# A change to a kernel

A Trainium2 kernel in raw Bass. Each change is traced through the code before it is run; then its result is given, and at the end why.

## The inputs

From the reference program:

~~~python
D_MODEL = 1024
BATCH = 1
SEQ = 256
DEPTH = 2
N_MIXERS = 2
N_GLA_LAYERS = (DEPTH + 1) // 2
N_DIFF_LAYERS = DEPTH // 2
RMS_EPS = 1e-6
GLA_HEADS = 4
GLA_DK = D_MODEL // 2 // GLA_HEADS
GLA_DV = D_MODEL // GLA_HEADS
GLA_GATE_RANK = 16
GLA_TAU = 16.0
GLA_CHUNK = 64
GLA_QK = GLA_HEADS * GLA_DK
GLA_V = GLA_HEADS * GLA_DV
GLA_IN = 2 * GLA_QK + 2 * GLA_V + GLA_GATE_RANK
DIFF_HEADS = D_MODEL // 128
DIFF_DH = 64
DIFF_DV = 2 * DIFF_DH
DIFF_QK = 2 * DIFF_HEADS * DIFF_DH
DIFF_VW = DIFF_HEADS * DIFF_DV
DIFF_IN = 2 * DIFF_QK + DIFF_VW
ROPE_DIMS = DIFF_DH // 4
ROPE_THETA = 500000.0
Q_BLOCK = 128
PEER_HEADS = 8
PEER_NKEYS = 128
PEER_N_EXPERTS = PEER_NKEYS * PEER_NKEYS
PEER_DKEY = 128
PEER_TOPK = 16
PEER_TOKEN_BLOCK = 128
kernel_name = "hybrid_gla_diffattn_peer"
_drawn_inputs = setup_inputs
def setup_inputs(seed: int = 0) -> dict:
    key = jax.random.key(seed)
    ks = jax.random.split(key, 24)
    f32 = jnp.float32
    D = D_MODEL
    def nrm(k, shape, scale):
        return jax.random.normal(k, shape, f32) * scale
    x = jax.random.normal(ks[0], (BATCH, SEQ, D), f32)
    positions = jnp.broadcast_to(jnp.arange(SEQ, dtype=jnp.int32)[None, :], (BATCH, SEQ))
    return {
        "x": x,
        "positions": positions,
        "norm_mix": 1.0 + nrm(ks[1], (DEPTH, D), 0.02),
        "norm_ffn": 1.0 + nrm(ks[2], (DEPTH, D), 0.02),
        "norm_final": 1.0 + nrm(ks[3], (D,), 0.02),
        "gla_w_in": nrm(ks[4], (N_GLA_LAYERS, D, GLA_IN), D ** -0.5),
        "gla_w_gate_up": nrm(ks[5], (N_GLA_LAYERS, GLA_GATE_RANK, GLA_QK), GLA_GATE_RANK ** -0.5),
        "gla_b_gate": nrm(ks[6], (N_GLA_LAYERS, GLA_QK), 0.1),
        "gla_norm": 1.0 + nrm(ks[7], (N_GLA_LAYERS, GLA_HEADS, GLA_DV), 0.02),
        "gla_w_out": nrm(ks[8], (N_GLA_LAYERS, GLA_V, D), GLA_V ** -0.5),
        "diff_w_in": nrm(ks[9], (N_DIFF_LAYERS, D, DIFF_IN), D ** -0.5),
        "diff_lambda_q1": nrm(ks[10], (N_DIFF_LAYERS, DIFF_DH), 0.1),
        "diff_lambda_k1": nrm(ks[11], (N_DIFF_LAYERS, DIFF_DH), 0.1),
        "diff_lambda_q2": nrm(ks[12], (N_DIFF_LAYERS, DIFF_DH), 0.1),
        "diff_lambda_k2": nrm(ks[13], (N_DIFF_LAYERS, DIFF_DH), 0.1),
        "diff_norm": 1.0 + nrm(ks[14], (N_DIFF_LAYERS, DIFF_HEADS, DIFF_DV), 0.02),
        "diff_w_out": nrm(ks[15], (N_DIFF_LAYERS, DIFF_VW, D), DIFF_VW ** -0.5),
        "peer_w_query": nrm(ks[16], (DEPTH, D, PEER_HEADS * 2 * PEER_DKEY), D ** -0.5),
        "peer_sub_keys": nrm(ks[17], (DEPTH, PEER_HEADS, 2, PEER_NKEYS, PEER_DKEY), PEER_DKEY ** -0.5),
        "peer_u": nrm(ks[18], (DEPTH, PEER_N_EXPERTS, D), D ** -0.5),
        "peer_v": nrm(ks[19], (DEPTH, PEER_N_EXPERTS, D), PEER_HEADS ** -0.5),
    }
def setup_inputs(seed=0):
    import zlib
    import numpy as np
    out = dict(_drawn_inputs(seed))
    spreads = {}
    factors = {'norm_final': 3.006, 'diff_lambda_q1': 6.422, 'diff_norm': 3.406}
    for name, (base, spread) in spreads.items():
        noise = np.random.default_rng([zlib.crc32(name.encode()), seed]).standard_normal(out[name].shape)
        drawn = base * np.exp(spread * noise) if base else spread * noise
        out[name] = __import__('jax').numpy.asarray(drawn.astype(out[name].dtype))
    for name, factor in factors.items():
        out[name] = (out[name] * factor).astype(out[name].dtype)
    return out
~~~

## The kernel

This version passes the check below. Parts that the changes do not touch are left out, as marked.

~~~python
import math
from contextlib import ExitStack
import numpy as np
import concourse.bass as bass
from concourse import mybir
P = 128
D = 1024
KD = D // P
SEQ = 256
NT = SEQ // P
EPS = 1e-6
NEG = -3.0e38
BANK = 512
GH, GDK, GDV, GCH, GRANK, GTAU = 4, 128, 256, 64, 16, 16.0
NCH = SEQ // GCH
DH, DDH, DDV = 8, 64, 128
ROPE, THETA = 16, 500000.0
PH, NK, TOPK = 8, 128, 16
HP = 2 * PH
# ... lines 20 to 40 stand in the diff
ATT_T = IN_END[5] + TURN
NORM_O = ATT_T + DH * HEAD + 2
OUT_T = NORM_O + 3
OUT_END = [OUT_T + 1 + KD * IN_STEP * (b + 1) for b in range(2)]
FFN_T = OUT_END[1] + 1
# ... lines 46 to 89 stand in the diff
    ctx = ExitStack()
    with ctx:
        def sb(name, shape, dt=f32):
            return ctx.enter_context(nc.sbuf_tensor(name, shape, dt))
        sems = {}
        def S(name):
            if name not in sems:
                sems[name] = ctx.enter_context(nc.semaphore(name))
            return sems[name]
# ... lines 99 to 101 left out
        raw = sb("raw", [P, 4, D])
        ident = sb("ident", [P, P])
# ... lines 104 to 114 left out
        g_e3 = sb("g_e3", [P, D])
        work = sb("work", [P, 8 * D])
        bank_all = ctx.enter_context(nc.psum_tensor("banks", [P, 8 * BANK], f32))
        def bank(b, n=1):
            return bank_all[:, b * BANK:(b + n) * BANK]
        def ar(off, n):
            return arena[:, off:off + n]
        def unit_bank(kind, n):
            return 4 + (UNITS.index((kind, n)) + 1) % 4
# ... lines 124 to 150 stand in the diff
        @block.sync
        def _(sp):
            for m in range(NT):
                sp.dma_start(h[:, m, :], x[0, m * P:(m + 1) * P, :]).then_inc(S(f"x{m}_loaded"), 16)
            sp.wait_ge(S("small_loaded"), 16 * 5)
            for half, loaded in ((0, "win_top_loaded"), (1, "win_bottom_loaded")):
                k0 = half * KD // 2
                sp.dma_start(ar(k0 * 512, WBLK // 2).rearrange("p (k n) -> p k n", n=512),
                             gla_w_in[0].rearrange("(k p) n -> p k n", p=P)[:, k0:k0 + KD // 2, 0:512]
                             ).then_inc(S(loaded), 16)
# ... lines 161 to 169 stand in the diff
                             cols(peer_w_query[0], 512 * blk, 512 * blk + 512)).then_inc(S(f"wq_loaded{blk}"), 16)
# ... lines 171 to 178 stand in the diff
                for j in range(2 * blocks):
                    n = 24 * m + first + j
                    if n == 0:
                        sp.wait_ge(S("listed"), NT * LISTS)
                    elif n > 3:
                        sp.wait_ge(S("half_used"), n - 3)
# ... lines 185 to 192 left out
            sp.wait_ge(S("ffn1_rows"), NT)
            sp.dma_start(ar(A_GAIN, D), norm_final.rearrange("(a n) -> a n", a=1).broadcast_to([P, D])
                         ).then_inc(S("gfinal_loaded"), 16)
            for m in range(NT):
                sp.wait_ge(S("out_ready"), m + 1)
                sp.dma_start(out[0, m * P:(m + 1) * P, :], ar(A_FINAL + m * D, D)).then_inc(S("out_stored"), 16)
            sp.wait_ge(S("out_stored"), 16 * NT)
        @block.gpsimd
        def _(pool):
            pool.memset(ident[:], 0.0).then_inc(S("const0"), 1)
# ... lines 203 to 226 left out
            pool.affine_select(out=causal_add[:], in_=causal_add[:], compare_op=ALU.is_ge, fill=NEG,
                               base=0, pattern=[[-1, P]], channel_multiplier=1
# ... lines 229 to 279 stand in the diff
                        pe.wait_ge(S(f"hx{m}_ready"), 1)
                    for k in (2 * b, 2 * b + 1):
                        last = nc.tensor.transpose(
                            bank_all[:, k * SEQ + m * P:k * SEQ + (m + 1) * P],
                            ar(A_HX + m * D + k * P, P), ident[:])
                    if m:
                        last.then_inc(S("hx_transposed"), 1)
            def unit(kind, n):
                u = UNITS.index((kind, n))
                if u >= 4:
                    pe.wait_ge(S(f"{UNITS[u - 4][0]}_out"), UNITS[u - 4][1] + 1)
                return bank(unit_bank(kind, n))
# ... lines 292 to 304 left out
            def turned_heads(kind, n, beside=None):
# ... lines 306 to 308 left out
                dst = unit(kind, n)
# ... lines 310 to 319 left out
            def rows(kind, n, beside={}):
                m, half = n // 2, n % 2
                dst = unit(kind, n)
                if kind == "out":
                    w = work[:, half * WBLK:(half + 1) * WBLK]
                    loaded = f"wout_loaded{half}"
                else:
                    blk = {"v": 2, "r": 4}[kind] + half
                    w = ar(blk * WBLK, WBLK)
                    loaded = f"win_loaded{blk}"
                if m == 0:
                    pe.wait_ge(S(loaded), 16)
                for k in range(KD):
                    if kind == "out":
                        pe.wait_ge(S(("oT_low", "oT_high")[k // 4]), 4 * m + k % 4 + 1)
                    last = nc.tensor.matmul(dst, hnT[:, m, k, :], w[:, k * 512:(k + 1) * 512],
                                            start=(k == 0), stop=(k == KD - 1))
                    if k == KD - 1:
                        last.then_inc(S(f"{kind}_done"), 1)
                    if k in beside:
                        beside[k]()
            def gla_scores():
# ... lines 342 to 347 left out
                for m in range(NT):
# ... lines 349 to 352 left out
                    last.then_inc(S("aT_done"), 1)
            def gla_kv(n):
# ... lines 355 to 367 left out
                last.then_inc(S("kv_done"), 1)
            def gla_out(m):
# ... lines 370 to 385 left out
                last.then_inc(S("gla_o_done"), 1)
# ... lines 387 to 405 left out
            def query(m, b, beside=None):
                pe.wait_ge(S(f"wq_loaded{b}"), 16)
                pe.wait_ge(S("hn2T_ready"), 2 * m + 2)
                n = 4 * m + b
                dst = unit("query", n)
# ... lines 411 to 417 stand in the diff
                        last.then_inc(S("query_done"), 1)
                    if g == 0 and beside:
                        beside()
# ... lines 421 to 428 stand in the diff
                                            ar(A_KEYT + (4 * b + g) * P, P), start=True, stop=True)
                last.then_inc(S("scores_done"), 1)
            def expert_sum(n):
                tile = n // SLOTS
# ... lines 433 to 449 stand in the diff
            def block1(t, dst):
                nonlocal halves
# ... lines 452 to 461 left out
            def turn(src, b, done):
# ... lines 463 to 466 left out
            def diff(m, t):
                def scores(n):
# ... lines 469 to 496 left out
                first = m * DH
                for k in range(DH + 2):
# ... lines 499 to 501 left out
                    if k >= 2:
                        outputs(first + k - 2)
                    at(t + HEAD * k + 1)
                    if 1 <= k <= DH:
                        attn_transposes(first + k - 1)
            def layer1(m):
# ... lines 508 to 514 stand in the diff
                for b in range(6):
                    if b == 4:
                        at(t + IN_END[3])
                        pe.wait_ge(S("rope_ready"), 2 * m + 1)
                        turn(x1(X_Q), 6, "q_turned")
# ... lines 520 to 542 left out
                for b in range(4):
                    query1(m, b, t + Q_END[b] - 4 * KD * Q_STEP)
# ... lines 545 to 550 stand in the diff
                                            ar(A_KEYT1 + g * P, P), start=True, stop=True)
                last.then_inc(S("scores1_done"), 1)
            def query1(m, b, t):
                nonlocal halves
# ... lines 555 to 564 left out
                last.then_inc(S("half_used"), 2)
# ... lines 566 to 572 stand in the diff
            turned_heads("q", 0, gate)
# ... lines 574 to 578 left out
            rows("v", 1)
            rows("r", 0, {3: lambda: gla_kv(0), 5: lambda: gla_out(0)})
            rows("r", 1)
            rows("v", 2, {1: lambda: o_transposes(0)})
# ... lines 583 to 590 stand in the diff
            o_transposes(1)
# ... lines 592 to 598 stand in the diff
            query(1, 1, lambda: scores(1, 0))
            query(1, 2, lambda: scores(1, 1))
# ... lines 601 to 611 stand in the diff
            sl = S("small_loaded")
            for r0, src in ((0, norm_mix.rearrange("l (c p) -> (l c) p", p=P)),
                            (G_GLA, gla_norm[0].rearrange("h (c p) -> (h c) p", p=P)),
                            (G_DIFF, diff_norm[0]),
# ... lines 616 to 620 left out
            def root(n, width):
                act.wait_ge(S("mean_ready"), n)
                A(stat[:, ST_T:ST_T + width], stat[:, ST_V:ST_V + width], ACT.Sqrt).then_inc(S("root_ready"), 1)
            def hx_rows():
# ... lines 625 to 629 left out
                A(gains[:], bank(7)[:, 0:N_GAINS], ACT.Copy).then_inc(S("gains_ready"), 1)
                root(1, NT)
                act.wait_ge(S("scale_ready"), 1)
                A(ar(A_HX + D, D), h[:, 1, :], ACT.Copy, scale=stat[:, ST_Y + 1:ST_Y + 2]).then_inc(S("hx1_ready"), 1)
            def hx_turned():
                act.wait_ge(S("gains_ready"), 1)
                for k in (0, 1, 4, 5):
                    act.wait_ge(S("hx_transposed"), k // 2 + 1)
                    A(hnT[:, :, k, :], bank_all[:, k * SEQ:(k + 1) * SEQ].rearrange("p (m t) -> p m t", m=NT), ACT.Copy,
                      scale=gains[:, G_MIX + k:G_MIX + k + 1]).then_inc(S("hnT_act"), 1)
            def gate_low_out():
                act.wait_ge(S("gate_inner_done"), 1)
                A(gate_low, bank(4)[0:GRANK, 0:SEQ], ACT.Copy).then_inc(S("gate_low_ready"), 1)
            def unit_out(kind, n, dst, function=ACT.Copy, scale=1.0):
                act.wait_ge(S(f"{kind}_done"), n + 1)
                A(dst, bank(unit_bank(kind, n)), function, scale=scale).then_inc(S(f"{kind}_out"), 1)
# ... lines 646 to 649 left out
            def v_out(n):
                unit_out("v", n, ar(A_V + n * 512, 512))
            def r_out(n):
                unit_out("r", n, ar(A_R + n * 512, 512), ACT.Silu)
            def query_out(n):
# ... lines 655 to 662 stand in the diff
                if n >= 4:
                    act.wait_ge(S("listed"), n - 3)
                unit_out("scores", n, scores_of(n % 4))
            def gla_abs():
                act.wait_ge(S("z_ready"), 1)
                A(g_t, g_z, ACT.Abs).then_inc(S("act_chain"), 1)
            def gla_exp():
                act.wait_ge(S("act_chain"), 1)
                A(g_t, g_t, ACT.Exp, scale=-1.0).then_inc(S("act_chain"), 1)
            def gla_ln():
                act.wait_ge(S("act_chain"), 2)
                A(g_t, g_t, ACT.Ln, bias=1.0).then_inc(S("ln_ready"), 1)
            def gla_exps():
                act.wait_ge(S("x1_ready"), 1)
                A(g_e1, g_x, ACT.Exp, scale=1 / GTAU).then_inc(S("exps_ready"), 1)
                act.wait_ge(S("exps_ready"), 1)
                A(g_e2, g_x, ACT.Exp, scale=-1 / GTAU).then_inc(S("exps_ready"), 1)
                A(g_e3[:], g_cum, ACT.Exp, scale=1 / GTAU).then_inc(S("exps_ready"), 1)
                last_cum = g_cum.rearrange("p (g c) -> p g c", c=GCH)[:, :, GCH - 1]
                A(stat[:, ST_DEC:ST_DEC + GH * NCH], last_cum, ACT.Exp, scale=1 / GTAU).then_inc(S("exps_ready"), 1)
                act.wait_ge(S("x2_ready"), 1)
                A(g_e4, g_t, ACT.Exp, scale=1 / GTAU).then_inc(S("exps_ready"), 1)
            def gla_keys():
                act.wait_ge(S("kn_transposed"), 1)
                A(ar(A_KN, 1024), bank(2, 2), ACT.Copy).then_inc(S("kn_ready"), 1)
            def squared(m):
                return ar(A_HN + D, D) if m else raw[:, 0, :]
            def o_squares(m):
                act.wait_ge(S("gla_o_done"), m + 1)
# ... lines 692 to 699 left out
            def o_turned(m, ks):
                for k in ks:
                    act.wait_ge(S("o_transposed"), 2 * m + k // 4 + 1)
                    A(hnT[:, m, k, :], bank_all[:, k * P:(k + 1) * P], ACT.Copy,
                      scale=gains[:, G_GLA + k:G_GLA + k + 1]).then_inc(S(("oT_low", "oT_high")[k // 4]), 1)
            def squares2(m):
                act.wait_ge(S("out_out"), 2 * m + 2)
                A(squared(m), h[:, m, :], ACT.Square, accum_out=stat[:, ST_SS:ST_SS + 1]
                  ).then_inc(S("squares_summed"), 1)
                root(3 + 2 * m, 1)
            def hn2_turned(m, half):
                act.wait_ge(S("hn2_transposed"), 2 * m + half + 1)
                A(ar(A_HN + m * D + half * 512, 512), bank(2 + half), ACT.Copy).then_inc(S("hn2T_ready"), 1)
            def sincos():
                act.wait_ge(S("angles_ready"), 1)
                A(ar(A_RT, 64), ar(A_RT, 64), ACT.Sin).then_inc(S("sincos_ready"), 1)
# ... lines 716 to 754 stand in the diff
            def gained1(turned, m, b, gain, done):
                act.wait_ge(S(turned), m + 1)
                for k in range(KD):
                    last = A(x1(X_T, k * P, P), bank_all[:, b * BANK + k * P:b * BANK + (k + 1) * P], ACT.Copy,
                             scale=gains[:, gain + k:gain + k + 1])
# ... lines 760 to 774 left out
            def diff(m, t):
                w, first = (m + 1) * P, m * DH
# ... lines 777 to 787 left out
                act.wait_ge(S("diff_o_done"), first + DH)
# ... lines 789 to 793 left out
            def layer1(m):
# ... lines 795 to 809 left out
                A(ar(A_KT, DH * SEQ).rearrange("p (h k) -> p h k", k=SEQ)[:, :, m * P:(m + 1) * P],
                  bank(6, 2).rearrange("p (h k) -> p h k", k=P), ACT.Copy).then_inc(S("k_T"), 1)
# ... lines 812 to 827 left out
            def rows_copied():
                act.wait_ge(S("ffn1_rows"), NT)
                act.wait_ge(S("sc1_evicted"), 4 * NT)
                A(bank(6, 2), hrows[:, NT - 1, :], ACT.Copy).then_inc(S("rows_copied"), 1)
# ... lines 832 to 852 left out
            o_turned(0, range(KD // 2))
# ... lines 854 to 865 stand in the diff
            o_squares(1)
            o_root(1)
# ... lines 868 to 893 stand in the diff
            at(FINAL)
# ... lines 895 to 901 stand in the diff
        @block.vector
        def _(dve):
# ... lines 904 to 910 left out
            def rsqrt(ss, v, y, t, n, width, roots):
# ... lines 912 to 919 left out
                V.scalar_tensor_tensor(out=stat[:, y:y + n], in0=stat[:, t:t + n], scalar=1.5,
                                       in1=stat[:, y:y + n], op0=ALU.add, op1=ALU.mult).then_inc(S("scale_ready"), 1)
# ... lines 922 to 931 left out
            def hx_turned():
                dve.wait_ge(S("gains_ready"), 1)
                for k in (2, 3, 6, 7):
                    dve.wait_ge(S("hx_transposed"), k // 2 + 1)
                    V.tensor_scalar(hnT[:, :, k, :], bank_all[:, k * SEQ:(k + 1) * SEQ].rearrange("p (m t) -> p m t", m=NT),
                                    gains[:, G_MIX + k:G_MIX + k + 1], None, ALU.mult).then_inc(S("hnT_dve"), 1)
# ... lines 938 to 1074 left out
            def diff(m, t):
                w, first = (m + 1) * P, m * DH
# ... lines 1077 to 1133 left out
            def attended(m):
                t = BASE[m]
                diff(m, t + ATT_T)
                for b in range(2):
# ... lines 1138 to 1140 left out
                    V.tensor_tensor(hs, hs, bank(4 + b), ALU.add).then_inc(S("out1_added"), 1)
# ... lines 1142 to 1149 left out
            def step(ins):
                nonlocal steps
                steps += 1
                ins.then_inc(S("search_step"), 1)
# ... lines 1154 to 1179 stand in the diff
                        add_out(1, 1)
                    if ticks == HN2_T:
                        hn2_rows(1)
# ... lines 1183 to 1191 stand in the diff
            def search(tile, b):
                t = SEARCH[tile * LISTS + b]
# ... lines 1194 to 1200 stand in the diff
                    at(min(t + spent / FILL_NS, latest))
                def two_rounds(n, ns, src, top, idx):
# ... lines 1203 to 1215 left out
                if tile < NT:
                    dve.wait_ge(S("scores_out"), tile * LISTS + b + 1)
                    sc, cand, e = scores_of(b), ar(A_CAND, 2 * 256), ar(A_EQ, 2 * 256)
                else:
                    dve.wait_ge(S("sc1_evicted"), tile * LISTS - 7 + b)
# ... lines 1221 to 1236 left out
                g3 = ar(gg, LIST).rearrange("p (g k) -> p g k", k=TOPK)
# ... lines 1238 to 1263 left out
                V.tensor_tensor(places[:, first:first + LIST].bitcast(i32), ar(ij, LIST), ar(ij + LIST, LIST),
                                ALU.add).then_inc(S("listed"), 1)
            def settle(n):
                g3 = ar(A_GG + n * LIST % PICKS, LIST).rearrange("p (g k) -> p g k", k=TOPK)
                sm = A_SM
                dve.wait_ge(S("gate_exps"), n + 1)
                step(V.tensor_reduce(ar(sm, 2), g3, AX.X, ALU.add))
# ... lines 1271 to 1278 stand in the diff
                for half in range(2):
                    hs = h[:, m, half * 512:(half + 1) * 512]
                    V.tensor_tensor(hs, hs, bank(2 * m + half), ALU.add).then_inc(S("h_updated"), 1)
            def final(m):
# ... lines 1283 to 1286 left out
                V.scalar_tensor_tensor(out=ar(A_FINAL + m * D, D), in0=h[:, m, :], scalar=stat[:, ST_Y:ST_Y + 1],
                                       in1=ar(A_GAIN, D), op0=ALU.mult, op1=ALU.mult).then_inc(S("out_ready"), 1)
# ... lines 1289 to 1307 left out
            search(0, 1)
            search(0, 2)
# ... lines 1310 to 1320 stand in the diff
            turned(0, 0)
            turned(0, 1)
            attended(0)
            search(2, 0)
# ... lines 1325 to 1328 left out
            search(2, 3)
            turned(1, 1)
            attended(1)
            for b in range(LISTS):
# ... lines 1333 to 1344 stand in the diff
    import concourse.bacc as _bacc
    from concourse import mybir as _mybir
# ... lines 1347 to 1352 stand in the diff
        args.append(nc.dram_tensor(f"in_{name}_dram", a.shape, _mybir.dt.from_np(a.dtype), kind="ExternalInput").ap())
    for i, (shape, dtype) in enumerate(_OUTS):
        dt = _mybir.dt.from_np(_np.dtype(dtype))
        args.append(nc.dram_tensor(f"out_{i}_dram", shape, dt, kind="ExternalOutput").ap())
# ... lines 1357 to 1359 left out
~~~

## The check

Each version is built for the chip and then run in the instruction-level simulator with its race detector on. The run must end, and the outputs must be finite and agree with the reference within bounds. A version can fail by a data race, a semaphore race, a deadlock, NaN or inf, wrong values, a read of memory that it has not written, or a refusal by the build. The simulator fills memory that was never written with NaN and refuses most reads of bytes that still belong to an earlier tile.

## Change 1, to the kernel above

~~~diff
--- before.py
+++ after.py
@@ -20,21 +20,18 @@
 SLOTS = PH * TOPK
 PICKS = NT * SLOTS
 NEXP = NK * NK
-GRP = 8
-BUFS = 8
+DIAGS = 8
 LIST = 2 * TOPK
 LISTS = SLOTS // LIST
 TILES = 2 * NT
 ROWS = TILES * SLOTS
 FILL_NS = 1000
-V_FIRST = LAG = 16
-PLAN = ((0, 0, 0), (V_FIRST, V_FIRST, 0), (ROWS, ROWS, ROWS - LAG),
-        (ROWS + LAG // 2, ROWS, ROWS))
-TICKS = PLAN[-1][0]
 START = (0, 128, 256, 384)
-BASE = (148, 276)
-FINAL = 430
+BASE = (134, 262)
+FINAL = 398
 LANDED = 4
+AHEAD = 7
+TICKS = ROWS + LANDED + 4
 IN_T, IN_STEP, TURN = 5, 0.65, 1.5
 HEAD = 2
 IN_END = [IN_T + KD * IN_STEP * (b + 1) + (TURN if b > 3 else 0) for b in range(6)]
@@ -46,44 +43,58 @@
 Q_T, Q_STEP = FFN_T + 4.5, 0.16
 Q_END = [Q_T + 4 * KD * Q_STEP * (b + 1) for b in range(4)]
 SEARCH_T, PAIR_T = Q_END[0] + 3, 16
-SEARCH = [0, 6, 28, 50, 66, 82, 98, 114] + [t + SEARCH_T + PAIR_T * b for t in BASE for b in range(LISTS)]
+SEARCH = [0, 6, 28, 50, 66, 84, 100, 112] + [t + SEARCH_T + PAIR_T * b for t in BASE for b in range(LISTS)]
 SEARCH[10], SEARCH[11] = BASE[1] + 2, BASE[1] + IN_END[1] + 2
-GATE_LAG, SETTLE_FIRST, WEIGH_FIRST = 4, 12, 14
-ADD_T, HN2_T = (11, 15), 17
-QUERY_T, QUERY_TICKS = {3: 20, 4: 32, 5: 44, 6: 56, 7: 68}, 10
+GATE_LAG, SETTLE_FIRST = 4, 8
+ADD_T, HN2_T = (8, 10), 12
+QUERY_T, QUERY_TICKS = {2: 10, 3: 22, 4: 38, 5: 56, 6: 74, 7: 90}, 14
+TURN2_T = 16
+ANGLES_T = 112
 UNITS = (("q", 0), ("q", 1), ("k", 0), ("k", 1), ("v", 0), ("v", 1), ("r", 0), ("r", 1), ("v", 2), ("out", 0),
-         ("out", 1), ("v", 3), ("keys", 0), ("query", 0), ("scores", 0), ("keys", 1), ("keys", 2), ("keys", 3),
-         ("r", 2), ("r", 3), ("query", 1), ("scores", 1), ("out", 2), ("out", 3), ("query", 2),
+         ("out", 1), ("v", 3), ("query", 0), ("scores", 0), ("r", 2), ("r", 3), ("query", 1), ("scores", 1), ("out", 2), ("out", 3), ("query", 2),
          ("query", 3), ("scores", 2), ("query", 4), ("scores", 3), ("query", 5), ("scores", 4),
          ("query", 6), ("scores", 5), ("query", 7), ("scores", 6), ("scores", 7))
+def query_ticks(n):
+    return 4 if n == 2 else QUERY_TICKS
 def needed_at(n):
     return START[n // LISTS] + n % LISTS * LIST
-def placed(t, which):
-    if t < 0:
-        return 0
-    for a, b in zip(PLAN, PLAN[1:]):
-        if t < b[0]:
-            return a[which] + (b[which] - a[which]) * (t - a[0]) // (b[0] - a[0])
-    return ROWS
-def u_at(t):
-    return placed(t, 1)
-def v_at(t):
-    return placed(t, 2)
+def groups():
+    out, n = [], 0
+    while n < ROWS:
+        narrow = all(not b + ATT_T - 2 <= n + LANDED < b + NORM_O + 2 for b in BASE)
+        size = 2 if narrow or n % 4 else 4
+        out.append((n, size))
+        n += size
+    return out
+GROUPS = groups()
+SUM_T = [first + size + LANDED + j for first, size in GROUPS for j in range(size)]
 WBLK = KD * 512
 A_Q, A_K, A_V, A_R, A_HX, A_KEYT = 24576, 25600, 26624, 28672, 28672, 30720
 A_WQ = 8192
 A_AT, A_ST, A_KN = (2560, 0), (3072, 512, 1536), 4096
 A_QRY, A_SC = 2560, (3072, 3584, 0, 512)
 A_HN, A_CAND, A_EQ = 26624, 28672, 29184
-A_UROWS, A_VROWS = 4096, 8192
 A_TS, A_TI, A_TIF, A_BS, A_BP, A_PAF, A_IJ, A_SM, A_GG = 24576, 24832, 25088, 25344, 25472, 25600, 25856, 26112, 26128
 A_PA = A_TI
 A_HALF = (0, 2048, 16384, 18432)
-A_KEYN1, A_GAIN, A_RT, A_DV, A_KT, A_KEYT1, A_FINAL = 20480, 22528, 23552, 26624, 28672, 30720, 30720
+A_GAIN, A_RT, A_DV, A_KT, A_KEYT1, A_FINAL = 22528, 23552, 26624, 28672, 30720, 30720
+ROW = 2 * D
+EARLY = ("raw0", "raw1", 6144, 4096, "work0", "work1", "work2", "work3")
+LATE = (8192, 10240, 12288, 14336, 20480, "raw0", "raw1", 6144, 4096)
+def homes():
+    home, turn, before, last, used = [], [], [], {}, {}
+    for n in range(ROWS):
+        at = EARLY[n % len(EARLY)] if n < SLOTS else LATE[(n - SLOTS) % len(LATE)]
+        home.append(at)
+        turn.append(used.get(at, 0))
+        before.append(last.get(at, -1))
+        used[at], last[at] = used.get(at, 0) + 1, n
+    return home, turn, before
+HOME, TURNS, BEFORE = homes()
 def trunk_kernel(nc, x, positions, norm_mix, norm_ffn, norm_final,
                  gla_w_in, gla_w_gate_up, gla_b_gate, gla_norm, gla_w_out,
                  diff_w_in, lq1, lk1, lq2, lk2, diff_norm, diff_w_out,
-                 peer_w_query, peer_sub_keys, peer_u, peer_v, out):
+                 peer_w_query, peer_keys_t, peer_uv, out):
     f32, f32r, bf16 = mybir.dt.float32, mybir.dt.float32r, mybir.dt.bfloat16
     i32, u32 = mybir.dt.int32, mybir.dt.uint32
     ALU, ACT, AX = mybir.AluOpType, mybir.ActivationFunctionType, mybir.AxisListType
@@ -124,27 +135,30 @@
         G_MIX, G_GLA, G_DIFF, G_BG, N_GAINS = 0, 16, 24, 32, 36
         ST_SS, ST_V, ST_Y, ST_T, ST_DEC = 0, 8, 16, 24, 32
         words = hnT[:].rearrange("p m k t -> p (m k t)")
-        dots, acts, weights, places, diags = (words[:, o:o + n] for o, n in (
-            (0, PICKS), (PICKS, PICKS), (2 * PICKS, PICKS), (3 * PICKS, PICKS), (4 * PICKS, BUFS * P)))
+        dots, acts, weights, places = (words[:, k * PICKS:(k + 1) * PICKS] for k in range(4))
+        diags = g_e3
         def x1(unit, off=0, n=D):
             return work[:, unit * D + off:unit * D + off + n]
         X_HX, X_T, X_Q, X_K, X_QT, X_S, X_P, X_TMP = range(8)
         X_ATT, X_O, X_SQ, X_QRY, X_SC, X_CAND, X_EQ = X_HX, X_Q, X_K, X_Q, X_QT, X_P, X_HX
         def scores_of(b):
             return ar(A_SC[b], 512)
-        def u_rows(n):
-            n %= BUFS
-            if n < 4:
-                return raw[:, n, :]
-            return ar(A_UROWS + (n - 4) * D, D)
-        def v_rows(n):
-            if n < SLOTS:
-                return x1(n % BUFS)
-            return ar(A_VROWS + n % BUFS * D, D)
+        def pair(n):
+            at = HOME[n]
+            if at in ("raw0", "raw1"):
+                return raw[:].rearrange("p u d -> p (u d)")[:, int(at[3:]) * ROW:(int(at[3:]) + 1) * ROW]
+            if at in ("work0", "work1", "work2", "work3"):
+                return work[:, int(at[4:]) * ROW:(int(at[4:]) + 1) * ROW]
+            return ar(at, ROW)
+        def u_row(n):
+            return pair(n)[:, 0:D]
+        def v_row(n):
+            return pair(n)[:, D:ROW]
+        def wait_landed(engine, n):
+            engine.wait_ge(S(f"pair_loaded_{HOME[n]}"), 16 * (TURNS[n] + 1))
         g_z, g_t, g_cum, g_x = (raw[:, u, :] for u in range(4))
         g_e1, g_e4, g_e2 = g_z, g_t, g_x
         g_ones = hrows[:, 0, :]
-        keys = raw[:, 2:4, :].rearrange("p u d -> p (u d)")
         block = ctx.enter_context(nc.Block())
         def cols(w, a, b):
             return w.rearrange("(k p) n -> p k n", p=P)[:, :, a:b]
@@ -161,9 +175,7 @@
             sp.wait_ge(S("gate_done"), 1)
             sp.dma_start(hrows[:, 1, :], norm_ffn[0].rearrange("(a n) -> a n", a=1).broadcast_to([P, D])
                          ).then_inc(S("gffn_loaded"), 16)
-            sp.wait_ge(S("aT_done"), NT)
-            sp.dma_start(keys.rearrange("p (g d) -> p g d", g=HP),
-                         peer_sub_keys[0].rearrange("h q n d -> n (h q) d")).then_inc(S("keys_loaded"), 16)
+            sp.dma_start(ar(A_KEYT, HP * P), peer_keys_t[0]).then_inc(S("keys_loaded"), 16)
             for blk in range(4):
                 sp.wait_ge(S(("v_done", "r_done")[blk // 2]), NT + blk % 2 + 1)
                 sp.dma_start(ar(A_WQ + blk * WBLK, WBLK).rearrange("p (k n) -> p k n", k=KD),
@@ -171,8 +183,7 @@
             sp.wait_ge(S("scores_done"), 4 * NT)
             for j, lq in enumerate((lq1, lk1, lq2, lk2)):
                 sp.dma_start(ar(A_RT + 256 + 64 * j, DDH), lq.broadcast_to([P, DDH])).then_inc(S("lam_loaded"), 16)
-            sp.dma_start(ar(A_KEYN1, HP * P).rearrange("p (g d) -> p g d", g=HP),
-                         peer_sub_keys[1].rearrange("h q n d -> n (h q) d")).then_inc(S("keys1_loaded"), 16)
+            sp.dma_start(ar(A_KEYT1, HP * P), peer_keys_t[1]).then_inc(S("keys1_loaded"), 16)
             sp.dma_start(ar(A_GAIN, D), norm_ffn[1].rearrange("(a n) -> a n", a=1).broadcast_to([P, D])
                          ).then_inc(S("gffn1_loaded"), 16)
             def load_halves(m, first, w, blocks):
@@ -229,51 +240,29 @@
                                ).then_inc(S("const"), 1)
             pool.wait_ge(S("const1"), 1)
             pool.memset(causalT[0:GCH, GCH:P], 0.0).then_inc(S("const"), 1)
-            def gather(table, n, rows, loaded):
+            table = peer_uv.rearrange("l e d -> (l e) d")
+            for n in range(ROWS):
+                if n % LIST == 0:
+                    pool.wait_ge(S("listed"), n // LIST + 1)
+                if n == 3:
+                    pool.wait_ge(S("kv_done"), 3)
+                if n in (4, 6):
+                    pool.wait_ge(S("out_done"), n // 2 + 1)
+                if n == SLOTS:
+                    pool.wait_ge(S("scores_done"), 4 * NT)
+                if BEFORE[n] >= 0:
+                    pool.wait_ge(S("v_used"), BEFORE[n] + 1)
                 o = n % PICKS
                 pool.indirect_dma_start(
-                    rows(n), None, table.rearrange("l e d -> (l e) d"),
+                    pair(n), None, table,
                     bass.IndirectOffsetOnAxis(ap=places[:, o:o + 1].bitcast(u32), axis=0)
-                    ).then_inc(S(f"{loaded}{n % BUFS}"), 16)
-            for t in range(TICKS):
-                for n in range(v_at(t), v_at(t + 1)):
-                    if n < BUFS and n % 4 == 0:
-                        pool.wait_ge(S("out_done"), 3 + n // 4)
-                    if n == SLOTS:
-                        pool.wait_ge(S("scores_done"), 4 * NT)
-                    if n >= BUFS:
-                        pool.wait_ge(S("v_used"), n - BUFS + 1)
-                    gather(peer_v, n, v_rows, "v_loaded")
-                for n in range(u_at(t), u_at(t + 1)):
-                    if n % LIST == 0:
-                        pool.wait_ge(S("listed"), n // LIST + 1)
-                    if n == 2:
-                        pool.wait_ge(S("keys_done"), 4)
-                    if n == 4:
-                        pool.wait_ge(S("kv_done"), 3)
-                    if n >= BUFS:
-                        pool.wait_ge(S("u_dotted"), n - BUFS + 1)
-                    gather(peer_u, n, u_rows, "u_loaded")
+                    ).then_inc(S(f"pair_loaded_{HOME[n]}"), 16)
         @block.tensor
         def _(pe):
             pe.wait_ge(S("ident_ready"), 1)
             pe.wait_ge(S("small_loaded"), 16 * 5)
             nc.tensor.transpose(bank(7)[:, 0:N_GAINS], gain_rows[:], ident[0:N_GAINS, 0:N_GAINS]
                                 ).then_inc(S("gains_transposed"), 1)
-            def key_transposes(n):
-                pe.wait_ge(S("keys_loaded"), 16)
-                dst = unit("keys", n)
-                for g in range(4):
-                    last = nc.tensor.transpose(dst[:, g * P:(g + 1) * P], keys[:, (4 * n + g) * P:(4 * n + g + 1) * P],
-                                               ident[:])
-                last.then_inc(S("keys_done"), 1)
-            def key1_transposes():
-                pe.wait_ge(S("keys1_loaded"), 16)
-                pe.wait_ge(S("scores_out"), 4 * NT)
-                for g in range(HP):
-                    last = nc.tensor.transpose(bank_all[:, 4 * BANK + g * P:4 * BANK + (g + 1) * P],
-                                               ar(A_KEYN1 + g * P, P), ident[:])
-                last.then_inc(S("keys1_transposed"), 1)
             def hx_transposes():
                 for m, b in ((0, 0), (0, 1), (1, 0), (0, 2), (1, 1), (0, 3), (1, 2), (1, 3)):
                     if b == 0:
@@ -411,7 +400,7 @@
                 for g in range(4):
                     for k in range(KD):
                         if n in QUERY_T:
-                            at(QUERY_T[n] + QUERY_TICKS * (KD * g + k + 1) / (4 * KD))
+                            at(QUERY_T[n] + query_ticks(n) * (KD * g + k + 1) / (4 * KD))
                         last = nc.tensor.matmul(dst[:, g * P:(g + 1) * P], ar(A_WQ + b * WBLK + k * 512 + g * P, P),
                                                 ar(A_HN + m * D + k * P, P), start=(k == 0), stop=(k == KD - 1))
                     if g == 3:
@@ -421,8 +410,8 @@
             def scores(m, b):
                 n = 4 * m + b
                 pe.wait_ge(S("query_out"), n + 1)
-                if m == 0:
-                    pe.wait_ge(S("keys_out"), b + 1)
+                if n == 0:
+                    pe.wait_ge(S("keys_loaded"), 16)
                 dst = unit("scores", n)
                 for g in range(4):
                     last = nc.tensor.matmul(dst[:, g * P:(g + 1) * P], ar(A_QRY + g * P, P),
@@ -433,17 +422,17 @@
                 if n % SLOTS == 0 and tile >= NT:
                     pe.wait_ge(S("h_updated"), 2 * (tile - NT + 1))
                 pe.wait_ge(S("diag_ready"), n + 1)
-                pe.wait_ge(S(f"v_loaded{n % BUFS}"), 16 * (n // BUFS + 1))
+                wait_landed(pe, n)
                 for half in range(2):
                     last = nc.tensor.matmul(bank(2 * (tile % NT) + half),
-                                            diags[:, n % BUFS * P:(n % BUFS + 1) * P],
-                                            v_rows(n)[:, half * 512:(half + 1) * 512],
+                                            diags[:, n % DIAGS * P:(n % DIAGS + 1) * P],
+                                            v_row(n)[:, half * 512:(half + 1) * 512],
                                             start=(n % SLOTS == 0), stop=(n % SLOTS == SLOTS - 1))
                 last.then_inc(S("v_used"), 1)
             summed = 0
             def at(t):
                 nonlocal summed
-                while summed < v_at(int(t) - LANDED):
+                while summed < ROWS and SUM_T[summed] < int(t):
                     expert_sum(summed)
                     summed += 1
             halves = 0
@@ -508,7 +497,8 @@
                 t = BASE[m]
                 at(t + 3)
                 pe.wait_ge(S("mix_rows"), m + 1)
-                pe.wait_ge(S("keys1T_ready"), 1)
+                if m == 0:
+                    pe.wait_ge(S("scores_out"), 4 * NT)
                 turn(x1(X_HX), 4, "mix_turned")
                 at(t + IN_T)
                 pe.wait_ge(S("mix_T"), m + 1)
@@ -545,6 +535,7 @@
                 at(t + Q_END[3] + 1)
                 scores1(m, 3)
             def scores1(m, b):
+                pe.wait_ge(S("keys1_loaded"), 16)
                 pe.wait_ge(S("qry1_evicted"), 4 * m + b + 1)
                 for g in range(4 * b, 4 * b + 4):
                     last = nc.tensor.matmul(bank(4 + b)[:, g % 4 * P:(g % 4 + 1) * P], x1(X_QRY, g * P, P),
@@ -566,7 +557,6 @@
                 halves += 2
             def first_query():
                 hn2_transposes(0)
-                key_transposes(0)
                 query(0, 0)
             hx_transposes()
             gate_inner()
@@ -583,8 +573,6 @@
             rows("out", 0)
             rows("out", 1)
             rows("v", 3, {0: lambda: gla_kv(1), 3: first_query, 4: lambda: scores(0, 0)})
-            for n in range(1, 4):
-                key_transposes(n)
             rows("r", 2, {3: lambda: gla_kv(2)})
             rows("r", 3, {5: lambda: gla_out(1)})
             query(0, 1)
@@ -592,7 +580,9 @@
             scores(0, 1)
             rows("out", 2)
             rows("out", 3)
+            at(QUERY_T[2])
             query(0, 2)
+            at(TURN2_T)
             hn2_transposes(1)
             query(0, 3, lambda: scores(0, 2))
             query(1, 0, lambda: scores(0, 3))
@@ -601,11 +591,9 @@
             query(1, 3, lambda: scores(1, 2))
             at(QUERY_T[7] + QUERY_TICKS + 2)
             scores(1, 3)
-            at(116)
-            key1_transposes()
             for m in range(NT):
                 layer1(m)
-            at(TICKS + LANDED)
+            at(TICKS)
         @block.scalar
         def _(act):
             A = nc.scalar.activation
@@ -655,8 +643,6 @@
                 if n:
                     act.wait_ge(S("scores_done"), n)
                 unit_out("query", n, ar(A_QRY, 512))
-            def keys_out(n):
-                unit_out("keys", n, ar(A_KEYT + n * 512, 512))
             def scores_out(n):
                 if n == 0:
                     act.wait_ge(S("states_ready"), 2)
@@ -716,39 +702,41 @@
             def lam_exps():
                 act.wait_ge(S("lam_dots"), 1)
                 A(stat[:, 50:52], stat[:, 48:50], ACT.Exp).then_inc(S("lam_exps"), 1)
-            def keys1_out():
-                act.wait_ge(S("keys1_transposed"), 1)
-                A(ar(A_KEYT1, HP * P), bank(4, 4), ACT.Copy).then_inc(S("keys1T_ready"), 1)
             def gate_exps(n):
                 act.wait_ge(S("gate_args"), n + 1)
                 gg = ar(A_GG + n * LIST % PICKS, LIST)
                 A(gg, gg, ACT.Exp).then_inc(S("gate_exps"), 1)
                 act.preload_act_table(ACT.Gelu)
-            ticks = acted = diagonals = raised = 0
-            def expert_act(g):
-                o = slice(g * GRP % PICKS, g * GRP % PICKS + GRP)
-                act.wait_ge(S("u_dotted"), (g + 1) * GRP)
-                A(acts[:, o], dots[:, o], ACT.Gelu).then_inc(S("gelu_done"), 1)
-            def diagonal(n):
-                act.wait_ge(S("weighted"), n // GRP + 1)
-                if n == 0:
-                    act.wait_ge(S("out_done"), 4)
-                if n >= BUFS:
-                    act.wait_ge(S("v_used"), n - BUFS + 1)
-                A(diags[:, n % BUFS * P:(n % BUFS + 1) * P], ident[:], ACT.Copy,
-                  scale=weights[:, n % PICKS:n % PICKS + 1]).then_inc(S("diag_ready"), 1)
+            ticks = acted = raised = 0
+            def expert_weights(g):
+                first, size = GROUPS[g]
+                o = first % PICKS
+                act.wait_ge(S("u_dotted"), first + size)
+                A(acts[:, o:o + size], dots[:, o:o + size], ACT.Gelu).then_inc(S("gelu_done"), 1)
+                act.wait_ge(S("settled"), first // LIST + 1)
+                act.wait_ge(S("gelu_done"), g + 1)
+                for n in range(first, first + size):
+                    o = n % PICKS
+                    A(weights[:, o:o + 1], acts[:, o:o + 1], ACT.Copy, scale=ar(A_GG + o, 1)
+                      ).then_inc(S("weighted"), 1)
+                for n in range(first, first + size):
+                    o = n % PICKS
+                    if n == 0:
+                        act.wait_ge(S("gla_o_done"), NT)
+                    if n >= DIAGS:
+                        act.wait_ge(S("v_used"), n - DIAGS + 1)
+                    act.wait_ge(S("weighted"), n + 1)
+                    A(diags[:, n % DIAGS * P:(n % DIAGS + 1) * P], ident[:], ACT.Copy, scale=weights[:, o:o + 1]
+                      ).then_inc(S("diag_ready"), 1)
             def at(t):
-                nonlocal ticks, acted, diagonals, raised
+                nonlocal ticks, acted, raised
                 while ticks < int(t):
                     while raised < TILES * LISTS and needed_at(raised) <= ticks:
                         gate_exps(raised)
                         raised += 1
-                    while acted < u_at(ticks - LANDED) // GRP:
-                        expert_act(acted)
+                    while acted < len(GROUPS) and sum(GROUPS[acted]) - 1 + LANDED <= ticks:
+                        expert_weights(acted)
                         acted += 1
-                    while diagonals < v_at(ticks):
-                        diagonal(diagonals)
-                        diagonals += 1
                     ticks += 1
             def evicted(dst, src, done, scale=1.0):
                 A(dst, src, ACT.Copy, scale=scale).then_inc(S(done), 1)
@@ -854,12 +842,9 @@
             v_out(2)
             squares2(0)
             hn2_turned(0, 0)
-            keys_out(0)
             query_out(0)
             scores_out(0)
             v_out(3)
-            for n in range(1, 4):
-                keys_out(n)
             act.preload_act_table(ACT.Silu)
             r_out(2)
             r_out(3)
@@ -868,26 +853,24 @@
             query_out(1)
             o_turned(1, range(KD))
             scores_out(1)
-            at(12)
+            at(ADD_T[1] + 1)
+            squares2(1)
+            at(QUERY_T[2] + query_ticks(2))
             query_out(2)
-            at(16)
-            squares2(1)
-            at(18)
+            at(TURN2_T + 1)
             hn2_turned(1, 0)
             hn2_turned(1, 1)
             for n in range(3, 4 * NT):
-                at(QUERY_T[n] + 3)
+                at(QUERY_T[n] + 4)
                 scores_out(n - 1)
-                at(QUERY_T[n] + QUERY_TICKS)
+                at(QUERY_T[n] + query_ticks(n))
                 query_out(n)
             at(QUERY_T[7] + QUERY_TICKS + 2)
             scores_out(4 * NT - 1)
-            at(104)
+            at(ANGLES_T + 1)
             sincos()
             lam_exps()
             act.preload_act_table(ACT.Gelu)
-            at(118)
-            keys1_out()
             for m in range(NT):
                 layer1(m)
             rows_copied()
@@ -895,7 +878,7 @@
             act.wait_ge(S("h_updated"), 6)
             squares1(12, 0)
             act.preload_act_table(ACT.Gelu)
-            at(TICKS + LANDED)
+            at(TICKS)
             act.preload_act_table(ACT.Sqrt)
             act.wait_ge(S("h_updated"), 8)
             squares1(13, 1)
@@ -1154,26 +1137,21 @@
             def ordered():
                 dve.wait_ge(S("search_step"), steps)
             def dot(n):
-                dve.wait_ge(S(f"u_loaded{n % BUFS}"), 16 * (n // BUFS + 1))
+                wait_landed(dve, n)
                 o = n % PICKS
                 normed = hrows[:, o // SLOTS, :]
                 if n >= ROWS - SLOTS:
                     dve.wait_ge(S("rows_copied"), 1)
                     normed = bank(6, 2)
-                V.tensor_tensor_reduce(out=u_rows(n), in0=u_rows(n), in1=normed, scale=1.0,
+                V.tensor_tensor_reduce(out=u_row(n), in0=u_row(n), in1=normed, scale=1.0,
                                        scalar=0.0, op0=ALU.mult, op1=ALU.add, accum_out=dots[:, o:o + 1]
                                        ).then_inc(S("u_dotted"), 1)
-            def weigh(g):
-                o = g * GRP % PICKS
-                dve.wait_ge(S("gelu_done"), g + 1)
-                V.tensor_tensor(weights[:, o:o + GRP], acts[:, o:o + GRP], ar(A_GG + o, GRP), ALU.mult
-                                ).then_inc(S("weighted"), 1)
-            ticks = weighed = settled = 0
+            ticks = settled = 0
             def at(t):
-                nonlocal ticks, weighed, settled
+                nonlocal ticks, settled
                 while ticks < int(t):
-                    for n in range(u_at(ticks - LANDED), u_at(ticks - LANDED + 1)):
-                        dot(n)
+                    if 0 <= ticks - LANDED < ROWS:
+                        dot(ticks - LANDED)
                     if ticks == ADD_T[0]:
                         add_out(1, 0)
                     if ticks == ADD_T[1]:
@@ -1183,9 +1161,6 @@
                     while settled < TILES * LISTS and max(needed_at(settled) + GATE_LAG, SETTLE_FIRST) <= ticks:
                         settle(settled)
                         settled += 1
-                    while ticks >= WEIGH_FIRST and weighed < u_at(ticks - LANDED - 2) // GRP:
-                        weigh(weighed)
-                        weighed += 1
                     ticks += 1
             def tops(off, half, b):
                 return ar(off + b * 4 * TOPK, 4 * TOPK).rearrange("p (h q k) -> p h q k", h=2, q=2)[:, :, half, :]
@@ -1194,7 +1169,7 @@
                 at(t)
                 first = tile % NT * SLOTS + b * LIST
                 spent = 0
-                latest = START[tile] + b * LIST - 1
+                latest = START[tile] + b * LIST - AHEAD
                 def used(ns):
                     nonlocal spent
                     spent += ns
@@ -1271,8 +1246,8 @@
                 ordered()
                 step(V.reciprocal(ar(sm + 2, 2), ar(sm, 2)))
                 ordered()
-                step(V.tensor_tensor(g3, g3, ar(sm + 2, 2).unsqueeze(2).broadcast_to([P, 2, TOPK]), ALU.mult))
-                ordered()
+                V.tensor_tensor(g3, g3, ar(sm + 2, 2).unsqueeze(2).broadcast_to([P, 2, TOPK]), ALU.mult
+                                ).then_inc(S("settled"), 1)
             def add_experts(tile):
                 m = tile % NT
                 dve.wait_ge(S("v_used"), (tile + 1) * SLOTS)
@@ -1310,11 +1285,12 @@
             search(0, 3)
             search(1, 0)
             search(1, 1)
+            search(1, 2)
+            at(ANGLES_T)
             angles()
             reduced(0)
             reduced(1)
             lam_dots()
-            search(1, 2)
             search(1, 3)
             minus_lambda()
             mix_rows(0)
@@ -1333,12 +1309,12 @@
                 search(3, b)
             at(FINAL)
             final(0)
-            at(TICKS + LANDED)
+            at(TICKS)
             final(1)
 _INS = ["x", "positions", "norm_mix", "norm_ffn", "norm_final",
         "gla_w_in", "gla_w_gate_up", "gla_b_gate", "gla_norm", "gla_w_out",
         "diff_w_in", "diff_lambda_q1", "diff_lambda_k1", "diff_lambda_q2", "diff_lambda_k2",
-        "diff_norm", "diff_w_out", "peer_w_query", "peer_sub_keys", "peer_u", "peer_v"]
+        "diff_norm", "diff_w_out", "peer_w_query", "peer_keys_t", "peer_uv"]
 _OUTS = [((1, SEQ, D), "float32")]
 def kernel(**inputs):
     import numpy as _np
@@ -1347,6 +1323,8 @@
     from concourse.bass_utils import run_bass_kernel_spmd as _run
     nc = _bacc.Bacc("TRN2", target_bir_lowering=False, num_devices=1)
     arrays, args = {}, []
+    inputs["peer_uv"] = _np.concatenate([inputs["peer_u"], inputs["peer_v"]], axis=2)
+    inputs["peer_keys_t"] = _np.transpose(inputs["peer_sub_keys"], (0, 4, 1, 2, 3)).reshape(2, P, HP * NK)
     for name in _INS:
         a = _np.ascontiguousarray(inputs[name])
         arrays[f"in_{name}_dram"] = a
~~~

### Trace

1. Hunks in order.
 - Constants: `GRP`, `BUFS`, `PLAN` go; `DIAGS = 8`, `AHEAD = 7`, `TICKS = ROWS + LANDED + 4` = 520 come in. `BASE` is (134, 262) and `FINAL` is 398.
 - `UNITS` loses the four "keys" entries; `groups()`, `SUM_T` and `homes()` are added.
 - `diags` moves from `hnT` words to `g_e3`. `pair`, `u_row`, `v_row` and `wait_landed` replace the separate U and V slots.
 - SP loads transposed keys directly to `A_KEYT` and `A_KEYT1`.
 - Pool issues one gather per row, on `pair_loaded_{HOME}`.
 - PE loses the key transposes; `at` follows `SUM_T`.
 - ACT multiplies gelu by gate itself (`weighted`), waiting on the new `settled`.
 - DVE drops `weigh`; `settle` ends on `settled`; `angles()` moves after `search(1, 2)`.
 - Host: `peer_uv` and `peer_keys_t`.

2. Host layout. `transpose(0, 4, 1, 2, 3)` gives [layer, d, head, q, n], reshaped to [2, 128, 2048]. Column block `g` is (h q) with d on partitions, which is what the removed PE transposes produced. `peer_uv` has U in columns 0..1023 and V in 1024..2047, as `u_row` and `v_row` slice them. The row index into "(l e) d" keeps its meaning. Closed.

3. Homes of the early gathers. n=0 and 1 go to `raw0`, `raw1`; n=2 to arena 6144..8191; n=3 to 4096..6143; n=4..7 to `work0..3`.
 - `raw` held the GLA tensors, and `squares2(0)` scribbles on `raw[:, 0, :]`. Gather 0 waits `listed` 1, which needs `scores_out(0)`, after `squares2(0)` on ACT and after `gla_scores` on PE. Closed.
 - `A_KN` covers 4096..5119. The gather at 4096 is n=3, under `if n == 3: pool.wait_ge(S("kv_done"), 3)`. Home 6144 misses it. Closed.
 - `work0`, `work1` are output-weight half 0, last read by out unit 2; `n in (4, 6)` waits `out_done` 3, then 4. Closed.

4. Late homes. 8192..16383 and 20480..22527 lie in the query weights (8192..24575); `n == SLOTS` waits `scores_done` 8. They miss `A_HALF` (0..4095, 16384..20479) and `A_GAIN` (22528). Row 133 takes `raw0`, with `BEFORE` 120, so it waits `v_used` 121.

5. Can one load's count satisfy another's wait? Each home has its own semaphore, and a second gather there is issued only after `v_used` of the first, which PE raises after `wait_landed`. The Trainium skill warns against sharing a semaphore between DMAs in flight; here a home never has two. The dot writes U in place, and `v_used` follows `diag_ready`, which follows `u_dotted`. Closed.

6. `diags` in `g_e3`: 8 × 128 = 1024 columns fit. The first diagonal waits `gla_o_done` 2, after GLA's last outputs. Diagonal n waits `v_used` n-7. Scale operands are [P, 1] SBUF columns, legal for ACT, and `weighted` n+1 stands before the read. Closed as far as the printed readers go.

7. `A_GG` is now read by ACT. `settled` >= first//32+1 orders DVE's product before it. Tile 2 rewrites tile 0's columns after `add_experts(0)`'s wait for `v_used` 128; that count implies ACT's reads. In `settle`, dropping `ordered()` after the last product leaves only a later overwrite of `sm`, and the next `settle`'s `ordered()` after its `tensor_reduce` covers that product before the `reciprocal` writes what it read. Closed.

8. Key loads. `A_KEYT` = 30720 starts where `A_HX` and `A_R` end (28672 + 2048). The load follows the `gate_done` wait; other early tenants are in omitted lines. `keys1_loaded` refills it after `scores_done` 8, and `scores1` waits for it. PE's first layer-1 turn waits `scores_out` 8, replacing `keys1T_ready`. Closed.

9. Unit ring. Indices become query0 12, scores0 13, r2 14, r3 15, query1 16, scores1 17, out2 18, out3 19, query2 20, query3 21, scores2 22. Allocation order on PE is the same. scores2 waits `out_out` 3 (DVE tick 8); query4 waits `out_out` 4 (tick 10); both precede `QUERY_T[3]` = 22. Bank 4+(u+1)%4 agrees with the unit four before. Closed.

10. Groups and sums. Outside attention windows size is 2, so `SUM_T[n]` = n+6; inside it is n+8. Leaving a window, values dip (f+11, then f+10), but `at` walks `summed` in order, so this only delays one. Last: `SUM_T[511]` = 517 < 520. ACT's last group (510, 2) runs at tick 515, dot 511 at tick 515.

11. First ticks. ACT `at(11)` runs groups 0, 2, 4, needing dot 5 (DVE tick 9) and `settled` 1 (tick 8). DVE tick 8 needs out unit 2, which PE runs before `at(10)`. PE `at(10)` sums rows 0..3, for which ACT tick 7 suffices. `hn2_rows(1)` at tick 12 needs `squares2(1)`, issued after ACT `at(11)`. PE turns at 16, ACT evicts at 17. No cycle.

12. New coupling: dot n now needs sum n-8 (early) or n-9 (late), because U is freed only with V. At `sincos`, ACT has run ticks to 112, so diagonals through row 107. DVE `at(T)` needs sum T-13, so T may reach 120 before `angles()`. `search(1, 2)` starts at 100, so it has 20 ticks of filling. The sum of `used(ns)` is omitted; the spacings of 12 and 16 suggest it fits.

13. At `FINAL`, ACT runs ticks to 397, diagonals through 393, then waits `h_updated` 6 and runs `squares1(12, 0)`. If that omitted body contains a root, ACT waits for `mean_ready` from `final(0)`, after `search(3, 3)`, which starts at 262 + 85.2 + 48 = 395.2. Late homes let DVE reach T with T-14 <= 393, so T = 407. Could the search fill past 407? That needs about 12.8 µs of counted work, and `latest` = 473 does not cap it. Both the body and the costs are omitted, so this stays possible but unproved.

14. Midway, ACT `at(26)`: PE must reach 25 for scores 2; its sums through row 18 need ACT tick 23. DVE at tick 27 needs sum 15, `SUM_T` 21. Closed.

15. Weighing. Memory ordering closes throughout; the riskiest new access is the gather into a reused home, closed by `pool.wait_ge(S("v_used"), BEFORE[n] + 1)`. The remaining danger is a hang from step 13, then step 12, each dependent on unprinted costs. The forecast is a pass, with deadlock the main alternative.

Verdict before the run: it passes the check (chance of passing: 62 in 100).

### Result

The version deadlocked.

~~~text
DeadlockException: Deadlock detected!
simulate(): machine quiescent with 11 timeline(s) still parked — deadlock:
  Core 0: PL waits for PE, PE waits for ACT, ACT waits for DVE, DVE waits for PL.
  Core 0: PL is stuck at I-1821 (RegisterMove, just before kernel.py:256): v_used (Sem150) is 394 and must be >= 395. PE I-5254 (Matmult, kernel.py:427) would add 1, but comes 2 instructions after I-5252, where PE is stuck; 117 more instructions would add to it.
  Core 0: PE is stuck at I-5252 (EventSemaphore, just before kernel.py:427): diag_ready (Sem188) is 394 and must be >= 395. ACT I-8510 (Activation, kernel.py:729) would add 1, but comes 9 instructions after I-8498, where ACT is stuck; 117 more instructions would add to it.
  Core 0: ACT is stuck at I-8498 (Activation, kernel.py:750): h_updated (Sem211) is 4 and must be >= 6. DVE I-11786 (TensorTensor, kernel.py:1256) would add 1, but comes 10 instructions after I-11772, where DVE is stuck; 3 more instructions would add to it.
  Core 
~~~

## Trying a fix

Step 13 found this. PL's `v_used` 395 is `BEFORE` of row 403, likely the dot that DVE awaits at tick 407, while ACT holds at `h_updated` 6 with 394 diagonals, the bound from `FINAL` = 398. The message is cut. ACT must issue more groups first; moving `FINAL` does that and keeps the paired homes.

~~~diff
--- before.py
+++ after.py
@@ -29,5 +29,5 @@
 START = (0, 128, 256, 384)
 BASE = (134, 262)
-FINAL = 398
+FINAL = 416
 LANDED = 4
 AHEAD = 7
~~~

ACT now issues diagonals through row 411 before its wait, which alone would let DVE fill to tick 425; but `settle(13)` at DVE tick 420 waits for `gate_exps(13)`, which ACT issues only in its tick 416, behind that wait, so DVE can fill to tick 420, nearly 25 ticks after the last search starts at 395.2. DVE stood ten instructions before its first missing addition, which suggests a search end well below that. 416 also keeps the old distance of 154 from `BASE[1]`. The wait at `TICKS` needs no later gather. The main risk is a race or wrong value that the hang hid in left-out lines. Chance of passing: 85 in 100.

The patched version passed the check.

The run confirms that 18 more ticks before ACT's wait break the ring; it was not run on a chip. The patch cures this schedule by margin: DVE still hangs if the last search, whose costs are left out, fills past tick 420. The search end in the forecast is an inference from an instruction count. The patch gives up some of the earlier `final(0)` that the change brought. On paper, capping the last search's `latest` at 407 would also keep DVE out of the ring (not run).

## Why change 1 failed

The rule is that, before ACT stops for DVE, it must have made every diagonal that DVE's tick filling needs through `v_used`. In the earlier kernel `u_dotted` freed the U slots; at steady rate the V gathers ahead on Pool's queue waited for the sum 24 rows back. With the paired homes of the late rows, a gather waits for the sum 9 rows back. The Trainium skill on hangs lists unsatisfiable semaphore waits, so a chip would hang too (not run).

The trace in hindsight. Step 13 derived `T = 407` and the 12.8 µs correctly, then closed with "possible but unproved", and step 15 forecast a pass. It also hung the cycle on a root that `squares1` might contain, though the printed `act.wait_ge(S("h_updated"), 6)` blocks ACT before that call.

Printed constants pointed the other way. `PAIR_T` plans 16 ticks per list, more than 12.8: 395.2 + 16 is 411.2, past 407. The diff also cuts `BASE[1]` by 14 but `FINAL` by 32, so the gap after the last search's start fell from 20.8 ticks to 2.8; the patched version has 20.8 again. Step 12 used the spacings as evidence, but for `angles()` alone.

Step 12's own worry did not come about: ACT passed `sincos` in the failing run, and the patched version, with the same lines there, passed.

To carry over. When a change frees a gathered buffer only after a later engine's use, recompute how far each engine may run ahead, and at every tick where one stops for another compare that lead with the planned length of the work filling ticks there.
